# A change to a kernel

A Trainium2 kernel in raw Bass. Each change is traced through the code before it is run; then its result is given, and at the end why.

## The inputs

From the reference program:

~~~python
D_MODEL = 1024
BATCH = 1
SEQ = 512
DEPTH = 2
DEC_BATCH = 8
DEC_SEQ = 8
PAST_LEN = 2048
PAGE_SIZE = 128
D_MIX = D_MODEL
HEAD_DIM = 64
D_ATTN = D_MIX // 2
N_HEADS_A = D_ATTN // HEAD_DIM
ROPE_THETA = 500000.0
IDX_HEADS = 8
IDX_DIM = 64
TOPK_MAX = 256
Q_BLOCK = 128
D_POOL = D_MIX // 4
POOL_WINDOWS = (2, 4, 8, 16)
N_POOL_GROUPS = len(POOL_WINDOWS)
POOL_GROUP_DIM = D_POOL // N_POOL_GROUPS
POOL_STATE = max(POOL_WINDOWS) - 1
D_SGU = D_MIX - D_ATTN - D_POOL
SGU_HEADS = 4
SGU_HEAD_DIM = D_SGU // SGU_HEADS
CHUNK = 128
EPS = 1e-6
NEG_INF = -1e30
IN_SPLIT = (D_ATTN, D_ATTN, D_ATTN, IDX_HEADS * IDX_DIM, IDX_DIM, IDX_HEADS, D_ATTN,
            D_POOL, D_POOL, D_SGU, D_SGU, D_SGU)
IN_OFFSETS = tuple(int(o) for o in np.cumsum(IN_SPLIT)[:-1])
D_IN = int(sum(IN_SPLIT))
kernel_name = 'hybrid_dsa_pool_sgu_decode_step'
_drawn_inputs = setup_inputs
def setup_inputs(seed: int = 0) -> dict:
    key = jax.random.key(seed)
    ks = jax.random.split(key, 16)
    f32 = jnp.float32
    n_pages = PAST_LEN // PAGE_SIZE
    n_used = DEC_BATCH * n_pages
    n_pool = (n_used * 5) // 4
    page_table = jax.random.permutation(ks[0], n_pool)[:n_used].reshape(DEC_BATCH, n_pages).astype(jnp.int32)
    nrm = lambda k, s: jax.random.normal(k, s, f32)
    x_prompt = nrm(ks[1], (BATCH, SEQ, D_MODEL))
    x_sample = nrm(ks[2], (DEC_BATCH, DEC_SEQ, D_MODEL))
    cache_k = nrm(ks[3], (DEPTH, n_pool, PAGE_SIZE, N_HEADS_A, HEAD_DIM))
    cache_v = nrm(ks[4], (DEPTH, n_pool, PAGE_SIZE, N_HEADS_A, HEAD_DIM))
    cache_kidx = nrm(ks[5], (DEPTH, n_pool, PAGE_SIZE, IDX_DIM))
    state_pool = nrm(ks[6], (DEPTH, DEC_BATCH, POOL_STATE, D_POOL))
    norm_pre = 1.0 + 0.05 * nrm(ks[7], (DEPTH, D_MODEL))
    w_in = nrm(ks[8], (DEPTH, D_MODEL, D_IN)) * D_MODEL ** -0.5
    pool_w = nrm(ks[9], (DEPTH, N_POOL_GROUPS, POOL_GROUP_DIM, POOL_GROUP_DIM)) * POOL_GROUP_DIM ** -0.5
    pool_scale = 1.0 + 0.1 * nrm(ks[10], (DEPTH, D_POOL))
    sgu_w = nrm(ks[11], (DEPTH, SGU_HEADS, CHUNK, CHUNK)) * CHUNK ** -0.5
    sgu_b = 1.0 + 0.05 * nrm(ks[12], (DEPTH, SGU_HEADS, CHUNK))
    sgu_norm = 1.0 + 0.05 * nrm(ks[13], (DEPTH, D_SGU))
    w_out = nrm(ks[14], (DEPTH, D_MIX, D_MODEL)) * D_MIX ** -0.5
    norm_post = 1.0 + 0.05 * nrm(ks[15], (DEPTH, D_MODEL))
    return {'x_prompt': x_prompt, 'x_sample': x_sample, 'cache_k': cache_k, 'cache_v': cache_v,
            'cache_kidx': cache_kidx, 'state_pool': state_pool, 'page_table': page_table,
            'norm_pre': norm_pre, 'w_in': w_in, 'pool_w': pool_w, 'pool_scale': pool_scale,
            'sgu_w': sgu_w, 'sgu_b': sgu_b, 'sgu_norm': sgu_norm, 'w_out': w_out, 'norm_post': norm_post}
def setup_inputs(seed=0):
    import zlib
    import numpy as np
    out = dict(_drawn_inputs(seed))
    spreads = {}
    factors = {}
    for name, (base, spread) in spreads.items():
        noise = np.random.default_rng([zlib.crc32(name.encode()), seed]).standard_normal(out[name].shape)
        drawn = base * np.exp(spread * noise) if base else spread * noise
        out[name] = __import__('jax').numpy.asarray(drawn.astype(out[name].dtype))
    for name, factor in factors.items():
        out[name] = (out[name] * factor).astype(out[name].dtype)
    return out
~~~

## The kernel

This version passes the check below. Parts that the changes do not touch are left out, as marked.

~~~python
from contextlib import ExitStack
import numpy as np
import concourse.bass as bass
from concourse import mybir
F32 = mybir.dt.float32
I32 = mybir.dt.int32
ALU = mybir.AluOpType
ACT = mybir.ActivationFunctionType
AX_X = mybir.AxisListType.X
D = 1024
DEPTH = 2
SEQ = 512
NB, TQ = 8, 8
# ... lines 14 to 26 left out
NROW = SEQ + NS
PT_TILES = SEQ // P
ST = PT_TILES
# ... lines 30 to 33 left out
PAIRS = NB // 2
NCH = NPG // 4
RING = 8
BITS = 31
HW = NS // 2
KI0, KIW = 2048, 72
CHUNKS = (("qi", 1536, 512), ("q", 0, 512), ("k", 512, 512), ("v", 1024, 512),
          ("xg", 2632, 512), ("gc", 3656, 256), ("uv", 3144, 512), ("ga", 2120, 512))
CHUNK = {name: (i, c0, n) for i, (name, c0, n) in enumerate(CHUNKS)}
NW = len(CHUNKS) + 2
W_PIECES = {0: (("o", 4, 0), ("o", 4, 1), ("o", 4, 1)),
# ... lines 45 to 47 left out
            6: (("z", "gc", 0), ("z", "gc", 1), ("z", "gc", 1)),
            7: (("z", "uv", 4), ("z", "uv", 4), ("z", "uv", 0)),
            8: (("z", "ga", 0), ("z", "ga", 0), ("z", "ga", 1)),
            9: (("o", 1, 0), ("o", 1, 0), ("o", 2, 0))}
FIRST_TURNS = {("z", "qi", 0): 2}
# ... lines 53 to 58 left out
SEARCH_ROWS = (2 * ((_N // TQ) % PAIRS) + _N // HW) * TQ + _N % TQ
def _pack():
    parts = []
    def add(name, a):
# ... lines 63 to 67 left out
        parts.append(full)
# ... lines 69 to 72 left out
    for rt in range(PT_TILES):
# ... lines 74 to 81 left out
    for w in WINDOWS:
        inside = (s <= t) & (s > t - w)
        band.append(inside / w - (s == t))
        first = inside / np.minimum(w, t + 1) - (s == t)
        band0.append(first[:, :16])
        prev.append((((s - P) > t - w) / w)[:, :16])
        sb, sj = np.divmod(np.arange(NB * NSTATE), NSTATE)
        tb, tt = np.divmod(np.arange(NS), TQ)
        st_.append((sb[:, None] == tb[None]) & (sj[:, None] - NSTATE > tt[None] - w))
        st_[-1] = st_[-1] / w
        same = tb[:, None] == tb[None]
        new.append((same & (tt[:, None] <= tt[None]) & (tt[:, None] > tt[None] - w)) / w - np.eye(NS))
    add("band", np.stack(band, 1))
    add("band0", np.stack(band0, 1))
    add("prev", np.stack(prev, 1))
    add("pstate", np.stack(st_, 1))
    add("pnew", np.stack(new, 1))
    add("causal", np.where(t <= s, 0.0, -BIG))
    add("upper", (s <= t) * 1.0)
    r = np.arange(NS)
    b_, t_ = r // TQ, r % TQ
    new = np.where((b_[:, None] == b_[None]) & (t_[None] <= t_[:, None]), 0.0, -BIG)
    add("newmask", new[SEARCH_ROWS])
    pr = np.arange(P)
    add("ownhead", ((pr[:, None] // TQ) % (H // 2) == np.arange(H // 2)[None]) * 1.0)
    own_row = (pr[:, None] // NS == np.arange(16)[None] // TQ) & (pr[:, None] % TQ == np.arange(16)[None] % TQ)
    half = (pr // HW) % 2
    add("target", np.concatenate([own_row & (half == e)[:, None] for e in range(2)], 1) * 1.0)
    add("spread", (np.arange(P)[:, None] == t_[None]) * 1.0)
    add("block", (b_[:, None] == b_[None]) * 1.0)
    add("powers", np.tile(2.0 ** np.arange(BITS - 1, -1, -1)[None], (P, 1)))
    return np.concatenate(parts, 1)
CONSTS = _pack()
_ROW = np.arange(P)
SELECTORS = np.stack([SEARCH_ROWS[:, None] == 16 * p + ((_ROW // NS) * TQ + _ROW % TQ)[None]
                      for p in range(NB // 2)], 1).reshape(NS, -1).astype(np.float32)
SELECTORS = np.tile(SELECTORS, (2, 1))
BIT_TABLE = np.tile(np.append(1 << np.arange(BITS - 1, -1, -1), 0).astype(np.int32)[None], (P, 1))
HEADS = [(i, h) for i in range(PT_TILES) for h in range(H)]
SI = [(j, p) for j in range(NCH + 1) for p in range(PAIRS)]
MASK_PARTS = ((0, 1), (2, 3), (4,))
def _order():
    s = []
    def z(name, *tiles):
        s.extend(("z", name, rt) for rt in tiles)
    def rope(name, *tiles):
        s.extend(("rope", name, rt) for rt in tiles)
    def turned(name, *tiles):
        s.extend(("T", name, rt) for rt in tiles)
    def pi(i):
        s.extend(("pi", i, h) for h in range(H))
    def step(name, p, j):
        if name == "V":
            s.append(("turn", p, j))
        s.append((name, p, j))
    def pi(i):
        s.extend(("pi", i, h) for h in range(H))
    def masks(p, *parts):
        s.extend(("mask", p, n) for n in parts)
    def heads(m):
        if m < len(HEADS) // 2:
            s.extend(("qk", n) for n in (2 * m, 2 * m + 1))
            s.extend(("hexp", n) for n in (2 * m, 2 * m + 1))
    def weights(m):
        if m >= 0:
            s.extend(("pt", n) for n in (2 * m, 2 * m + 1))
    z("qi", ST)
    z("ki", ST)
    rope("qi", ST)
    rope("ki", ST)
    z("qi", 0)
    turned("qiT", ST)
    turned("kiT", ST)
    s.append(("x", 3))
    turned("whs", ST)
    s.append(("norm", 4))
    z("qi", 1)
# ... lines 159 to 246 stand in the diff
        7: ([("z", "ga", 1), ("gate", 0)], [("K", 3, 2), ("ln scale", ST), ("ln scale", 0), ("gaT", 0), ("yo", 1)]),
        8: ([("pool", ST)], [("pool w", ST), ("ln scale", 1), ("pool", 0), ("V", 2, 1), ("turn", 2, 2), ("pool w", 0)]),
        9: ([("z", "ga", 2)], [("K", 3, 3), ("pool", 1), ("gate", 1), ("yT", 0), ("pool w", 1), ("ln scale", 2)]),
        10: ([("o", 0)], [("V", 2, 2), ("turn", 2, 3), ("gaT", 1), ("ln scale", 3), ("snew", 3)]),
        11: ([("z", "ga", ST)], [("mask", 3, 0), ("pool", 2), ("mask", 3, 1), ("V", 2, 3), ("turn", 2, 4), ("pool w", 2),
# ... lines 252 to 258 stand in the diff
    for m in range(len(HEADS) // 2 + 1):
        heads(m)
        s += filler[m][0]
        weights(m - 1)
        s += filler[m][1]
        if m > 0:
            s.append(("pv", m - 1))
    s += [("V", 3, 3), ("turn", 3, 4), ("o", 3), ("V", 3, 4), ("od", 3), ("yo", 3), ("sT",), ("o", ST)]
    return s
ORDER = _order()
def _act_uses(step):
    kind = step[0]
    if kind in ("z", "pi", "snew"):
        return [step]
    if kind == "o":
        return [step + (0,)]
    if kind == "si":
        return [("si",) + SI[step[1]]]
    if kind == "K":
        return [("s",) + step[1:]]
    if kind == "turn":
        return [("pT",) + step[1:]]
    return []
def _dve_uses(step):
    kind = step[0]
    if kind == "T":
        return [step[1:]]
    if kind == "mask":
        return [("mk", step[1], n) for n in MASK_PARTS[step[2]]]
    if kind == "pool":
        return [("pl", step[1]), ("sg", step[1])]
    if kind == "pool w":
        return [("py", step[1])]
    if kind == "x":
        return [("x", RTO[step[1]], kh) for kh in range(2)]
    if kind == "sT":
        return [("gaTs",), ("yTs",)]
    if kind in ("yo", "qk", "pt", "gaT", "yT"):
        return [step]
    return []
ACT_USES = [u for step in ORDER for u in _act_uses(step)] + [("o", rt, 1) for rt in RTO]
DVE_USES = (
    [("x", rt, kh) for rt in RTO[:3] for kh in range(2)]
    + [u for step in ORDER for u in _dve_uses(step)]
)
ACT_NO = {u: n for n, u in enumerate(ACT_USES)}
DVE_NO = {u: n for n, u in enumerate(DVE_USES)}
NA, ND = len(ACT_USES), len(DVE_USES)
ACT_FULL = {u: sum(v[0] != "s" for v in ACT_USES[:n + 1]) for n, u in enumerate(ACT_USES)}
NF = max(ACT_FULL.values())
Z_STEPS = {name: [t[2] for t in ORDER if t[:2] == ("z", name)] for name in [c[0] for c in CHUNKS] + ["ki"]}
ROPED = {t[1:]: n + 1 for n, t in enumerate(t for t in ORDER if t[0] == "rope")}
NROPE = len(ROPED)
RELU = {t: n for n, t in enumerate(t for t in ORDER if t[0] in ("si", "pi", "turn"))}
PI = {t: n for n, t in enumerate(t for t in ORDER if t[0] == "pi")}
def _groups():
    out, first = [], {}
    for t in ORDER:
        if t[0] == "si":
            j, p = SI[t[1]]
            if j < NCH and p % 2 == 0:
                out.append(("ki", j, p))
            first[t] = len(out) - 1
        elif t[0] in ("K", "V") and t[2] < NCH:
            first[t] = len(out)
# ... lines 324 to 327 left out
LANDED = [16 * (8 if g[0] == "ki" else 2) for g in GROUPS]
# ... lines 329 to 331 left out
def build(nc, x_prompt, x_sample, k_pages_t, v_pages_n, kidx_t, state_pool, page_order, norm_pre_t, w_in, pool_w,
# ... lines 333 to 336 left out
    with ExitStack() as ctx:
# ... lines 338 to 341 left out
        bank = [ctx.enter_context(nc.psum_tensor(f"bank{i}", [P, 512], F32)) for i in range(4)]
# ... lines 343 to 364 left out
        V = vt[:, :].rearrange("p (t d) -> p t d", t=5)
# ... lines 366 to 394 left out
        gr = sb("gr", 5120)
        OB = [gr[:, 2560 + 512 * i:2560 + 512 * (i + 1)] for i in range(2)]
        GA = gr[:, 0:2560].rearrange("p (t d) -> p t d", t=5)
        YP = gr[:, 2560:3840].rearrange("p (t d) -> p t d", t=5)
        YS = gr[:, 3840:5120].rearrange("p (t d) -> p t d", t=5)
        small = sb("small", 1344)
        QC = small[:, 0:256].rearrange("p (c n) -> p c n", c=NC4)
        YOS = QC
        KNT = small[:, 256:512].rearrange("p (c n) -> p c n", c=NC4)
        QIB = small[:, 512:1024].rearrange("p (p2 b h q) -> p p2 b h q", p2=4, b=2, h=H)
        QIBf = small[:, 512:1024].rearrange("p (p2 n) -> p p2 n", p2=4)
        WHS = small[:, 1024:1280].rearrange("p (b n) -> p b n", b=NB)
        KINT = small[:, 1280:1344]
# ... lines 408 to 412 left out
        repb = sb("repb", PAIRS * P, mybir.dt.bfloat16)
        REP = repb[:, :].rearrange("p (a n) -> p a n", a=PAIRS)
# ... lines 415 to 425 left out
        bits = sb("bits", BITS + 1, I32)
# ... lines 427 to 466 left out
        init_done, pw_zeroed = sem("init_done"), sem("pool_w_zeroed")
# ... lines 468 to 470 left out
        roped = sem("roped")
        qi2_ready = sem("qi2_ready")
        wexp_ready = sem("wexp_ready")
        rs_pe, rs_dve = sem("relu_used_by_tensor"), sem("relu_used_by_vector")
# ... lines 475 to 517 left out
        def _(sp):
# ... lines 519 to 533 left out
            for l in range(DEPTH):
                for g, what in enumerate(GROUPS):
# ... lines 536 to 540 left out
                    if what[0] != "ki":
# ... lines 542 to 546 left out
                    if what[0] == "ki":
                        load_indexer_keys(sp, mybir.EngineType.SP, l, g, 0, group_in)
                    else:
                        cache = k_pages_t if what[0] == "K" else v_pages_n
# ... lines 551 to 563 left out
        def _(pool):
# ... lines 565 to 599 left out
            def load_small(l):
                if l > 0:
                    pool.wait_ge(dve_free, dve_no(l - 1, "yT", 3) + 1)
# ... lines 603 to 616 left out
            pool.dma_start(r2[:, 0:PAIRS * P], selectors).then_inc(const_in, 16)
# ... lines 618 to 623 left out
            for l in range(DEPTH):
# ... lines 625 to 627 left out
                store(kidx_prompt[l, 0], kidx_sample[l].rearrange("b t d -> (b t) d"), lambda rt: ZB[0:rows(rt), rt, 0:HD],
                      roped, lambda rt: l * NROPE + ROPED["ki", rt], st_ki)
# ... lines 630 to 634 left out
                store(v_prompt[l, 0].rearrange("s h d -> s (h d)"), v_sample[l].rearrange("b t h d -> (b t) (h d)"),
                      lambda rt: V[0:rows(rt), rt, :], act_free, lambda rt: act_no(l, "z", "v", rt) + 1, st_v)
# ... lines 637 to 648 left out
                pool.wait_ge(out_full, (l + 1) * PAIRS)
                pool.dma_start(GPOST, norm_post[l:l + 1, :].partition_broadcast(P)).then_inc(gpost_in, 16)
                if l + 1 < DEPTH:
                    pool.wait_ge(act_full, act_fulls(l, "z", "qi", 3))
# ... lines 653 to 655 left out
                    load_kw(l + 1)
                    for g in range(4):
                        load_odd_keys(l + 1, g)
                    load_small(l + 1)
                    load_w(l + 1, 1)
            pool.wait_ge(st_k, 16 * 5 * DEPTH)
            pool.wait_ge(st_v, 16 * 5 * DEPTH)
            pool.wait_ge(st_ki, 16 * 5 * DEPTH)
            pool.wait_ge(st_xb, 16 * 9 * DEPTH)
            pool.wait_ge(st_state, 16 * DEPTH)
            pool.wait_ge(st_cv, 16 * DEPTH)
            for i in range(5):
                pool.wait_ge(st_x[i], 16 * DEPTH)
        @block.scalar
        def _(act):
            def full(l, *u):
                act.wait_ge(act_full, act_fulls(l, *u))
                return act_banks[act_no(l, *u) % 2]
            def relu_buffer(l, t):
                n = RELU[t]
                if n < 2:
                    act.wait_ge(dve_full, dve_no(l, "qiT", ST) + 1)
                else:
                    t2 = [x for x in RELU if RELU[x] == n - 2][0]
                    if t2[0] == "si":
                        act.wait_ge(rs_pe, l * len(SI) + t2[1] + 1)
                    elif t2[0] == "pi":
                        act.wait_ge(rs_dve, l * len(PI) + PI[t2] + 1)
                    elif t2[2] < NCH:
                        act.wait_ge(group_used, l * NG + GROUP["V", t2[1], t2[2]] + 4)
                    else:
                        act.wait_ge(out_full, l * PAIRS + t2[1] + 1)
                return RS[n % 2]
            def evac_z(l, name, rt):
                m = rows(rt)
                b = full(l, "z", name, rt)
                if name == "ki":
                    nc.scalar.activation(ZB[0:m, rt, 0:HD], b[0:m, 0:HD], ACT.Copy)
                    nc.scalar.activation(WI[0:m, rt, :], b[0:m, HD:HD + H], ACT.Copy, scale=float(H) ** -0.5).then_inc(act_free, 1)
                elif rt == ST:
                    lo, hi = b[0:NS, :], b[NS:2 * NS, :]
                    if name == "xg":
                        nc.scalar.activation(ZA[0:m, rt, 0:DP], lo[:, 0:DP], ACT.Copy)
                        nc.scalar.activation(YP[0:m, rt, :], hi[:, 0:DP], ACT.Silu).then_inc(act_free, 1)
                    else:
                        w = CHUNK[name][2] // 2
                        dst = {"qi": ZA, "q": ZA, "k": ZB, "v": V, "uv": ZB, "gc": YS, "ga": GA}[name]
                        f = ACT.Silu if name in ("gc", "ga") else ACT.Copy
                        nc.scalar.activation(dst[0:m, rt, 0:w], lo[:, 0:w], f)
                        nc.scalar.activation(dst[0:m, rt, w:2 * w], hi[:, 0:w], f).then_inc(act_free, 1)
                elif name == "xg":
                    nc.scalar.activation(ZA[0:m, rt, 0:DP], b[0:m, 0:DP], ACT.Copy)
                    nc.scalar.activation(YP[0:m, rt, :], b[0:m, DP:2 * DP], ACT.Silu).then_inc(act_free, 1)
                elif name == "gc":
                    nc.scalar.activation(YS[0:m, rt, :], b[0:m, 0:DP], ACT.Silu).then_inc(act_free, 1)
                elif name == "ga":
                    nc.scalar.activation(GA[0:m, rt, :], b[0:m, :], ACT.Silu).then_inc(act_free, 1)
                else:
                    dst = {"qi": ZA, "q": ZA, "k": ZB, "v": V, "uv": ZB}[name]
                    nc.scalar.activation(dst[0:m, rt, :], b[0:m, :], ACT.Copy).then_inc(act_free, 1)
            def norm(l, i):
                rt = RTO[i]
                m = rows(rt)
                act.wait_ge(x_in[rt], 16 if l == 0 else 32)
                if l > 0:
                    act.wait_ge(x_new, (l - 1) * 5 + i + 1)
# ... lines 722 to 727 stand in the diff
                for s in ORDER:
                    if s[0] == "norm":
                        norm(l, s[1])
                    elif s[0] == "z":
                        name, rt = s[1:]
                        if name == "qi" and rt == ST and l > 0:
                            act.wait_ge(st_xb, 16 * 9 * l)
                        elif name == "ki" and rt == ST and l > 0:
                            act.wait_ge(dve_free, dve_no(l - 1, "yT", 3) + 1)
                        elif name == "q":
                            act.wait_ge(dve_full, dve_no(l, "qiT", rt) + 1)
                            if rt == ST:
                                act.wait_ge(qi2_ready, l + 1)
                        elif name == "k" and rt == ST:
                            act.wait_ge(st_ki, 16 * 5 * (l + 1))
                            act.wait_ge(st_cv, 16 * l)
                            act.wait_ge(dve_full, dve_no(l, "kiT", 0) + 1)
                        elif name == "v" and rt == ST and l > 0:
                            act.wait_ge(st_v, 16 * 5 * l)
                        elif name == "xg" and rt == ST:
                            act.wait_ge(dve_full, dve_no(l, "qT", 3) + 1)
                        elif name == "uv" and rt == ST:
                            act.wait_ge(st_k, 16 * 5 * (l + 1))
                            act.wait_ge(dve_full, dve_no(l, "kT", 3) + 1)
                        evac_z(l, name, rt)
                        if l == 0 and s == ("z", "ki", ST):
                            norm(0, 2)
                            norm(0, 3)
                    elif s[0] == "si":
                        j, p = SI[s[1]]
                        full(l, "si", j, p)
                        b = si_banks[s[1] % 2]
                        r = relu_buffer(l, s)
                        m, w = (P, 256) if j < NCH else (NS, NS)
                        nc.scalar.activation(r[0:m, 0:2 * w].rearrange("p (r n) -> p r n", r=2), b[0:m, :, 0:w], ACT.Relu)\
                            .then_inc(act_free, 1)
                    elif s[0] == "pi":
                        i, h = s[1:]
                        w = (i + 1) * P
                        b = full(l, "pi", i, h)
                        r = relu_buffer(l, s)
                        nc.scalar.activation(r[:, 0:w], b[:, 0:w], ACT.Relu).then_inc(act_free, 1)
                    elif s[0] == "K":
                        p, j = s[1:]
                        if l > 0 and j == 0 and p < 2:
                            act.wait_ge(x_new, l * 5)
                        act.wait_ge(group_used, l * NG + GROUP[s] + 4)
                        b = act_banks[act_no(l, "s", p, j) % 2]
                        nc.scalar.activation(SHC[p % 2][:, j * 512:(j + 1) * 512], b[:, :], ACT.Copy).then_inc(act_free, 1)
                    elif s[0] == "snew":
                        b = full(l, "snew", s[1])
                        nc.scalar.activation(SHN[s[1] % 2], b[:, 0:NS], ACT.Copy).then_inc(act_free, 1)
                    elif s[0] == "exp":
                        i = s[1] % 2
                        act.wait_ge(smax_ready, l * PAIRS + s[1] + 1)
                        nc.scalar.activation(SHC[i], SHC[i], ACT.Exp, bias=MXN[:, i:i + 1], scale=HD ** -0.5,
                                             accum_out=ESUM[:, 2 * i:2 * i + 1])
                        nc.scalar.activation(SHN[i], SHN[i], ACT.Exp, bias=MXN[:, i:i + 1], scale=HD ** -0.5,
                                             accum_out=ESUM[:, 2 * i + 1:2 * i + 2]).then_inc(exp_done, 1)
                    elif s[0] == "turn":
                        p, j = s[1:]
                        b = full(l, "pT", p, j)
                        r = relu_buffer(l, s)
                        m, w = (P, 512) if j < NCH else (NS, P)
                        nc.scalar.activation(r[0:m, 0:w], b[0:m, 0:w], ACT.Copy).then_inc(act_free, 1)
                    elif s[0] == "ln root":
                        act.wait_ge(ln_var, l + 1)
                        for rt in RTO:
                            m = rows(rt)
                            ins = nc.scalar.activation(RSTD[0:m, 5 + rt:6 + rt], VAR[0:m, 5 + rt:6 + rt], ACT.Sqrt)
                        ins.then_inc(ln_root, 1)
                    elif s[0] == "gaT":
                        i = s[1]
                        act.wait_ge(pvp_done, l * len(HEADS) // 2 + (i + 1) * H // 2)
                        act.wait_ge(dve_full, dve_no(l, "gaT", i) + 1)
# ... lines 803 to 824 left out
                for i, rt in enumerate(RTO):
# ... lines 826 to 838 left out
                    nc.scalar.activation(RSTD[0:m, 10:11], VAR[0:m, 10:11], ACT.Sqrt).then_inc(ostd_in, 1)
# ... lines 840 to 842 left out
        def _(dve):
# ... lines 844 to 856 left out
            def rope(view, m, heads, rt):
                rp = RP[ropes[0] % 2]
                if ropes[0] >= 2:
                    dve.wait_ge(roped, ropes[0] - 1)
                ropes[0] += 1
                z = view.rearrange("p (h d) -> p h d", h=heads)
                c = COS[0:m, rt:rt + 1, :].to_broadcast([m, heads, 16])
                r = rp[0:m, 0:heads * 16].rearrange("p (h d) -> p h d", h=heads)
                lo = SIN[0:m, rt:rt + 1, 0:8].to_broadcast([m, heads, 8])
                hi = SIN[0:m, rt:rt + 1, 8:16].to_broadcast([m, heads, 8])
                nc.vector.tensor_tensor(r[:, :, 0:8], z[:, :, 8:16], lo, ALU.mult)
                then(nc.vector.tensor_tensor(r[:, :, 8:16], z[:, :, 0:8], hi, ALU.mult))
                then(nc.vector.tensor_tensor(z[:, :, 0:16], z[:, :, 0:16], c, ALU.mult))
                return nc.vector.tensor_tensor(z[:, :, 0:16], z[:, :, 0:16], r, ALU.add)
# ... lines 871 to 937 left out
            def mask_and_max(l, p, part_no):
                i = p % 2
                if part_no == 0:
                    dve.wait_ge(act_free, act_no(l, "snew", p) + 1)
# ... lines 942 to 951 left out
                if part_no == 2:
# ... lines 953 to 955 left out
                    dve.wait_ge(smax_ready, l * PAIRS + p + 1)
            def own_heads(l, p):
                i = p % 2
                dve.wait_ge(exp_done, l * PAIRS + p + 1)
# ... lines 960 to 962 left out
                dve.wait_ge(out_full, l * PAIRS + p + 1)
# ... lines 964 to 967 left out
            def sample_out(l, p):
                b = full(l, "yo", p)
# ... lines 970 to 990 left out
            def copy_turned(l, name, rt):
                b = full(l, name, rt)
                four = b[:, :].rearrange("p (c n) -> p c n", c=4)
                if name == "qiT" and rt == ST:
# ... lines 995 to 999 left out
                elif name == "kiT":
# ... lines 1001 to 1011 left out
                elif rt == ST:
                    ins = nc.vector.tensor_copy(QC if name == "qT" else KNT, b[:, 0:256].rearrange("p (c n) -> p c n", c=NC4))
                else:
                    ins = nc.vector.tensor_copy({"qiT": QIT, "qT": QT, "kT": KT}[name][:, :, rt * P:(rt + 1) * P], four)
                ins.then_inc(dve_free, 1)
            def rope_step(l, name, rt):
                m = rows(rt)
                dve.wait_ge(act_free, act_no(l, "z", name, rt) + 1)
                if name == "ki":
                    rope(ZB[0:m, rt, 0:HD], m, 1, rt).then_inc(roped, 1)
# ... lines 1022 to 1024 left out
                else:
                    rope((ZB if name == "k" else ZA)[0:m, rt, :], m, H, rt).then_inc(roped, 1)
                if rt == ST and name == "qi":
# ... lines 1028 to 1032 left out
                if rt == ST and name == "ki":
# ... lines 1034 to 1055 left out
            def gate_heads(l, i):
                b = full(l, "gaT", i)
# ... lines 1058 to 1087 left out
            nc.vector.memset(small[:, 512:1024], 0.0).then_inc(init_done, 1)
            dve.wait_ge(init_done, 1)
# ... lines 1090 to 1094 left out
            then(nc.vector.tensor_copy(repb[:, :], r2[:, 0:PAIRS * P]))
# ... lines 1096 to 1098 left out
            for l in range(DEPTH):
                for s in ORDER:
# ... lines 1101 to 1104 left out
                    elif s[0] == "rope":
                        rope_step(l, s[1], s[2])
                        if l == 0 and s == ("rope", "qi", ST):
                            norm(0, 2)
                        elif l == 0 and s == ("rope", "ki", ST):
# ... lines 1110 to 1113 left out
                    elif s[0] == "queries":
                        dve.wait_ge(dve_free, dve_no(l, "qT", ST) + 1)
# ... lines 1116 to 1124 left out
                    elif s[0] == "sc":
                        j = s[1]
                        dve.wait_ge(rs_pe, l * len(SI) + PAIRS * (j + 1))
# ... lines 1128 to 1135 left out
                    elif s[0] == "sel":
# ... lines 1137 to 1144 left out
                    elif s[0] == "pi":
# ... lines 1146 to 1149 left out
                        dve.wait_ge(act_free, act_no(l, "pi", i, h) + 1)
# ... lines 1151 to 1163 left out
                    elif s[0] == "psel":
# ... lines 1165 to 1167 left out
                    elif s[0] == "ptake":
# ... lines 1169 to 1173 left out
                    elif s[0] == "od":
                        own_heads(l, s[1])
                    elif s[0] == "yo":
                        sample_out(l, s[1])
                    elif s[0] == "ln":
                        rt = s[1]
                        m = rows(rt)
                        dve.wait_ge(act_free, act_no(l, "z", "uv", rt) + 1)
# ... lines 1182 to 1205 left out
                    elif s[0] == "gaT":
                        gate_heads(l, s[1])
                    elif s[0] == "yT":
                        i = s[1]
                        b = full(l, "yT", i)
                        nc.vector.tensor_copy(HT[:, NC4:KC, i * P:(i + 1) * P], b[:, :].rearrange("p (c n) -> p c n", c=4))\
                            .then_inc(dve_free, 1)
                    elif s[0] == "sT":
                        dve.wait_ge(dve_free, dve_no(l, "yo", PAIRS - 1) + 1)
# ... lines 1215 to 1225 left out
                    dve.wait_ge(osq_done, l * 10 + 5 + i + 1)
                    then(nc.vector.tensor_tensor(VAR[0:m, 11:12], SS[0:m, 10 + i:11 + i], SS[0:m, 15:16], ALU.add))
                    nc.vector.tensor_scalar(VAR[0:m, 10:11], VAR[0:m, 11:12], 1.0 / D, EPS, ALU.mult, ALU.add).then_inc(ovar_ready, 1)
                    rstd_of(m, 10, ostd_in, l * 5 + i + 1)
                    o = OB[i % 2][0:m, :]
                    nc.vector.scalar_tensor_tensor(o, o, RSTD[0:m, 10:11], GPOST[0:m, 512:D], ALU.mult, ALU.mult)
                    dve.wait_ge(x_in[rt], 16 * (l + 2))
                    x = X[0:m, rt, 0:512]
                    then(nc.vector.scalar_tensor_tensor(x, ZA[0:m, rt, :], RSTD[0:m, 10:11], x, ALU.mult, ALU.add))
                    x = X[0:m, rt, 512:D]
                    ins = nc.vector.tensor_tensor(x, x, o, ALU.add)
                    ins.then_inc(x_new, 1)
                    if l + 1 < DEPTH and i > 0:
                        if i == 1:
                            dve.wait_ge(gpre_in, 16 * (l + 2))
                        norm(l + 1, i - 1)
                        if i >= 2:
                            copy_ht(l + 1, RTO[i - 2])
        @block.tensor
        def _(pe):
            def act_bank(l, *u):
                n = act_no(l, *u)
                if n >= 2:
                    pe.wait_ge(act_free, n - 1)
                return act_banks[n % 2]
            def dve_bank(l, *u):
                n = dve_no(l, *u)
                if n >= 2:
                    pe.wait_ge(dve_free, n - 1)
                return dve_banks[n % 2]
            def chunk_in(n):
                if n > 0:
                    pe.wait_ge(w_in_s[n % 2], 64 * ((n + 1) // 2))
            def sample_product(b, weights, w, parts=None):
                for k in range(KC):
                    if parts and k % 2 == 0:
                        pe.wait_ge(parts[k // 2], 16)
                    for t in range(2):
                        mm = pe.matmul(b[t * NS:(t + 1) * NS, 0:w // 2], HT[:, k, SEQ:SEQ + NS],
                                       weights[:, k, t * (w // 2):(t + 1) * (w // 2)],
                                       start=(k == 0), stop=(k == KC - 1), skip_group_check=True)
                return mm
            def project_tile(l, name, rt):
                m = rows(rt)
                first = rt == Z_STEPS[name][0]
                if name == "ki":
                    if first:
                        pe.wait_ge(kw_in, 16 * 3 * (l + 1))
                    weights, w = KW, KIW
                else:
                    ci, _, w = CHUNK[name]
                    n = l * NW + ci
                    if first:
                        chunk_in(n)
                    weights = [W[n % 2][:, k, 0:w] for k in range(KC)]
                b = act_bank(l, "z", name, rt)
                if name == "qi":
                    pe.wait_ge(dve_free, dve_no(l, "x", rt, 1) + 1)
                if rt == ST and name != "ki":
                    sample_product(b, W[n % 2], w, w_first if n == 0 else None).then_inc(act_full, 1)
                else:
                    for k in range(KC):
                        mm = pe.matmul(b[0:m, 0:w], HT[:, k, rt * P:rt * P + m], weights[k],
                                       start=(k == 0), stop=(k == KC - 1))
                    mm.then_inc(act_full, 1)
            def transpose_tile(l, name, z, rt, value):
                m = rows(rt)
                b = dve_bank(l, name, rt)
                if name == "qT" and rt == ST:
                    pe.wait_ge(sc_ready, (l + 1) * (NCH + 1))
                pe.wait_ge(roped, value)
                for c in range(NC4):
                    t = pe.transpose(b[:, c * m:(c + 1) * m], z[0:m, rt, c * P:(c + 1) * P], IDENT[0:m, 0:m])
                t.then_inc(dve_full, 1)
            def turned(l, name, rt):
                if name == "qiT" and rt == ST:
                    b = dve_bank(l, "qiT", rt)
                    pe.wait_ge(qi2_ready, l + 1)
                    for h in range(H):
                        t = pe.transpose(b[:, h * NS:(h + 1) * NS], QI2[:, h * P:(h + 1) * P], IDENT[0:NS, 0:NS])
                    t.then_inc(dve_full, 1)
                elif name == "kiT":
                    b = dve_bank(l, "kiT", rt)
                    if rt == ST:
                        pe.wait_ge(kid_ready, l * 5 + 1)
                        t = pe.transpose(b[:, 0:NS], ZB[0:NS, ST, 128:256], IDENT[0:NS, 0:NS])
                    else:
                        pe.wait_ge(kid_ready, (l + 1) * 5)
                        for i in range(PT_TILES):
                            t = pe.transpose(b[:, i * P:(i + 1) * P], ZB[:, i, 128:256], IDENT)
                    t.then_inc(dve_full, 1)
                elif name == "whs":
                    b = dve_bank(l, "whs", rt)
                    pe.wait_ge(wexp_ready, l + 1)
                    for e in range(NB):
                        t = pe.transpose(b[:, e * NS:(e + 1) * NS], WEXP[:, e * P:(e + 1) * P], IDENT[0:NS, 0:NS])
                    t.then_inc(dve_full, 1)
                elif name == "sgus":
                    b = dve_bank(l, "sgus", rt)
                    pe.wait_ge(wt_ready, l + 1)
                    pe.wait_ge(const_in, 48)
                    pe.matmul(b[0:NS, 0:32], SPREAD, WT[:, :, 0:TQ], start=True, stop=True)
                    pe.matmul(b[0:NS, 32:36], SPREAD, sbt[:, 0:4], start=True, stop=True).then_inc(dve_full, 1)
                else:
                    kind = {"qiT": "qi", "qT": "q", "kT": "k"}[name]
                    transpose_tile(l, name, ZB if name == "kT" else ZA, rt, l * NROPE + ROPED[kind, rt])
            def group(l, g):
                pe.wait_ge(group_in[g % 4], l * ALL_IN[g % 4] + ARRIVED[g])
                return 2 * (g % 4)
            def sample_scores(l, s):
                j, p = SI[s[1]]
                if s[1] == 0:
                    pe.wait_ge(dve_free, dve_no(l, "whs", ST) + 1)
                    if l > 0:
                        pe.wait_ge(pvp_free, l * PT_TILES)
                        pe.wait_ge(od_ready, l * PAIRS)
                if j == NCH:
                    keys = KINT
                elif p % 2 == 0:
                    keys = PG[group(l, GROUP[s])]
                else:
                    g = GROUP[s]
                    pe.wait_ge(odd_in[g % 4], 128 * (2 * l + g // 4 + 1))
                    keys = PG[2 * (g % 4) + 1]
                if act_no(l, "si", j, p) >= 2:
                    pe.wait_ge(act_free, act_no(l, "si", j, p) - 1)
                b = si_banks[s[1] % 2]
                w = 256 if j < NCH else NS
                for r, c in ((0, 0), (1, 1), (0, 1), (1, 0))[:4 if j < NCH else 1] + (((1, 0),) if j == NCH else ()):
                    batch, half = slice(r * HD, (r + 1) * HD), slice(c * NS, (c + 1) * NS)
                    mm = pe.matmul(b[half, r, 0:w], QIBf[batch, p, r * NS:(r + 1) * NS], keys[batch, c * w:(c + 1) * w],
                                   start=True, stop=True, tile_position=(r * HD, c * NS), skip_group_check=True)
                mm.then_inc(act_full, 1)
            def sum_heads(l, n):
                j, p = SI[n]
                w = 256 if j < NCH else NS
                rl = RS[RELU["si", n] % 2]
# ... lines 1363 to 1367 left out
                for r, c in ((0, 0), (1, 1), (0, 1), (1, 0))[:4 if j < NCH else 1] + (((1, 0),) if j == NCH else ()):
                    half, row = slice(c * NS, (c + 1) * NS), c * NS + r * HW
                    mm = pe.matmul(dve_banks[(j + c) % 2][row:row + HW, 0:w], WHS[half, 2 * p + r, :], rl[half, r * w:(r + 1) * w],
                                   start=(p == 0), stop=(p == PAIRS - 1), tile_position=(c * NS, row), skip_group_check=True)
# ... lines 1372 to 1374 left out
            def k_step(l, s):
# ... lines 1376 to 1379 left out
                for u in range(2):
                    two = []
                    for par in range(2):
                        s0 = group(l, GROUP[s] + 2 * u + par)
                        two.append(pg[:, s0 * DA:(s0 + 2) * DA].rearrange("p (e c n) -> p e c n", e=2, c=NC4))
# ... lines 1385 to 1393 left out
            def new_keys(l, p):
                if p == 0:
                    pe.wait_ge(dve_free, dve_no(l, "kT", ST) + 1)
                bk = act_bank(l, "snew", p)
# ... lines 1398 to 1418 left out
            def turn_weights(l, p, j):
                if j == 0:
                    pe.wait_ge(exp_done, l * PAIRS + p + 1)
# ... lines 1422 to 1429 left out
            def v_step(l, s):
                p, j = s[1:]
                r = RS[RELU["turn", p, j] % 2]
                pe.wait_ge(act_free, act_no(l, "pT", p, j) + 1)
                if j == 0 and l * PAIRS + p >= 2:
                    pe.wait_ge(od_ready, l * PAIRS + p - 1)
# ... lines 1436 to 1450 left out
                else:
                    if p == 0:
                        pe.wait_ge(act_free, act_no(l, "z", "v", ST) + 1)
                    for par in range(2):
                        for g in range(2):
                            r0 = par * NS + g * HW
                            mm = pe.matmul(acc[r0:r0 + HW, 0:DP], r[0:NS, r0:r0 + HW],
                                           V[0:NS, ST, g * DP:(g + 1) * DP], start=False, stop=True,
                                           tile_position=(0, r0), skip_group_check=True)
                    mm.then_inc(out_full, 1)
            def turn_out(l, p):
                bk = dve_bank(l, "yo", p)
                pe.wait_ge(od_ready, l * PAIRS + p + 1)
# ... lines 1464 to 1505 left out
            def prompt_values(l, m):
# ... lines 1507 to 1511 left out
                for kb in range(i + 1):
                    for e in range(2):
                        mm = pe.matmul(pvp_banks[i % 2][e * HD:(e + 1) * HD, c0:c0 + P], V[:, kb, (h + e) * HD:(h + e + 1) * HD],
# ... lines 1515 to 1527 left out
            def output_tile(l, rt, j):
# ... lines 1529 to 1532 left out
                if j == 0:
                    pe.wait_ge(dve_free, (dve_no(l, "yTs") if rt == ST else max(dve_no(l, "gaT", rt), dve_no(l, "yT", rt))) + 1)
# ... lines 1535 to 1543 left out
            pe.wait_ge(init_done, 1)
            turn_x(0, 0)
            turn_x(0, 1)
            for l in range(DEPTH):
                for s in ORDER:
# ... lines 1549 to 1554 left out
                    elif s[0] == "T":
                        turned(l, s[1], s[2])
# ... lines 1557 to 1560 left out
                    elif s[0] == "pi":
                        i, h = s[1:]
                        w = (i + 1) * P
                        if PI[s] == 0:
                            pe.wait_ge(dve_free, max(dve_no(l, "kiT", 0), dve_no(l, "qiT", 3)) + 1)
                        b = act_bank(l, "pi", i, h)
# ... lines 1567 to 1569 left out
                    elif s[0] == "K":
                        k_step(l, s)
                    elif s[0] == "snew":
# ... lines 1573 to 1575 left out
                    elif s[0] == "turn":
                        turn_weights(l, s[1], s[2])
                    elif s[0] == "V":
                        v_step(l, s)
                    elif s[0] == "yo":
# ... lines 1581 to 1599 left out
                    elif s[0] == "gaT":
                        i = s[1]
                        b = dve_bank(l, "gaT", i)
# ... lines 1603 to 1606 left out
                    elif s[0] == "yT":
                        i = s[1]
                        b = dve_bank(l, "yT", i)
# ... lines 1610 to 1633 left out
def kernel(**inputs):
# ... lines 1635 to 1647 left out
    laid["page_table"] = laid["page_table"].reshape(PAIRS, 2, NCH, 2, 2).transpose(0, 2, 3, 1, 4).reshape(1, NB * NPG)
# ... lines 1649 to 1653 left out
    for name, a in arrays.items():
        args.append(nc.dram_tensor(name, a.shape, _mybir.dt.from_np(a.dtype), kind="ExternalInput").ap())
    for i, shape in enumerate(_OUTS):
        args.append(nc.dram_tensor(f"out_{i}_dram", shape, F32, kind="ExternalOutput").ap())
    args.append(nc.dram_tensor("x_mid", [NROW, D], F32, kind="Internal").ap())
# ... lines 1659 to 1661 left out
~~~

## The check

Each version is built for the chip and then run in the instruction-level simulator with its race detector on. The run must end, and the outputs must be finite and agree with the reference within bounds. A version can fail by a data race, a semaphore race, a deadlock, NaN or inf, wrong values, a read of memory that it has not written, or a refusal by the build. The simulator fills memory that was never written with NaN and refuses most reads of bytes that still belong to an earlier tile.

## Change 1, to the kernel above

~~~diff
--- before.py
+++ after.py
@@ -159,88 +159,96 @@
     s.append(("x", 4))
     rope("qi", 0, 1)
     for n in range(len(SI) + 1):
-        if n == 2 * PAIRS:
-            z("qi", 2)
+        if n in (4, 8):
+            z("qi", 1 + n // 4)
+        if n in (8, 12):
+            rope("qi", n // 4)
         if n < len(SI):
             s.append(("si", n))
         if n > 0:
             s.append(("hs", n - 1))
             if n % PAIRS == 0:
                 s.append(("sc", n // PAIRS - 1))
-    s.append(("sel", 0, 5))
+    s.append(("sel", 0, 2))
     z("q", ST)
-    z("qi", 3)
+    turned("qiT", 0, 1)
     z("ki", 0, 1, 2, 3)
-    rope("qi", 2)
     rope("q", ST)
-    rope("qi", 3)
+    turned("qiT", 2, 3)
+    rope("ki", 0, 1, 2, 3)
+    z("q", 0)
     turned("qT", ST)
     s.append(("queries",))
-    turned("qiT", 0, 1, 2, 3)
+    turned("kiT", 0)
+    s.append(("sel", 2, 29))
+    z("q", 1)
     s.append(("K", 0, 0))
-    rope("ki", 0, 1, 2, 3)
-    z("q", 0)
-    turned("kiT", 0)
-    s.append(("sel", 5, 29))
+    z("q", 2)
     s.append(("K", 0, 1))
-    z("q", 1, 2)
-    s.append(("K", 0, 2))
     z("q", 3)
     z("k", ST)
+    s.append(("K", 0, 2))
+    z("k", 0)
     s.append(("K", 0, 3))
-    z("k", 0)
+    z("k", 1)
     s.append(("K", 1, 0))
-    z("k", 1, 2)
-    s.append(("K", 1, 1))
+    z("k", 2)
     rope("k", ST)
     s.append(("sel", 29, BITS))
     z("k", 3)
+    s.append(("K", 1, 1))
+    z("v", ST)
     turned("kT", ST)
     s += [("take",), ("snew", 0), ("K", 1, 2)]
-    z("v", ST, 0)
-    masks(0, 0, 1, 2)
-    s += [("exp", 0), ("K", 1, 3), ("snew", 1)]
+    z("v", 0)
+    masks(0, 0)
+    s.append(("K", 1, 3))
+    masks(0, 1)
+    s.append(("snew", 1))
+    masks(0, 2)
     pi(1)
+    s.append(("exp", 0))
+    pi(2)
     s.append(("turn", 0, 0))
-    masks(1, 0, 1, 2)
-    s += [("exp", 1), ("V", 0, 0)]
-    pi(2)
-    s.append(("turn", 0, 1))
+    masks(1, 0)
+    s.append(("V", 0, 0))
+    masks(1, 1, 2)
+    s.append(("exp", 1))
+    pi(3)
+    s += [("turn", 0, 1), ("psel", 0, 4)]
+    rope("q", 0)
     z("v", 1)
-    rope("q", 0)
-    s.append(("V", 0, 1))
-    pi(3)
-    s += [("turn", 0, 2), ("psel", 0, 3)]
+    s += [("V", 0, 1), ("turn", 0, 2)]
     rope("q", 1)
     z("v", 2)
     turned("qT", 0)
-    s += [("V", 0, 2), ("turn", 0, 3), ("psel", 3, 5)]
+    s += [("V", 0, 2), ("turn", 0, 3), ("psel", 4, 7)]
     rope("q", 2, 3)
     turned("qT", 1)
     z("v", 3)
-    s += [("V", 0, 3), ("turn", 0, 4), ("psel", 5, 9)]
+    s += [("V", 0, 3), ("turn", 0, 4), ("psel", 7, 12)]
     turned("qT", 2, 3)
     z("xg", ST, 0)
     rope("k", 0)
-    s += [("V", 0, 4), ("K", 2, 0), ("turn", 1, 0), ("od", 0), ("psel", 9, 12)]
+    s += [("V", 0, 4), ("K", 2, 0), ("turn", 1, 0), ("od", 0), ("psel", 12, 15)]
     rope("k", 1)
     z("xg", 1)
     turned("sgus", ST)
     turned("kT", 0)
-    s += [("V", 1, 0), ("turn", 1, 1), ("psel", 12, 14)]
+    s += [("V", 1, 0), ("turn", 1, 1), ("psel", 15, 18)]
     rope("k", 2, 3)
     z("xg", 2)
     z("gc", ST)
     turned("kT", 1)
-    s += [("K", 2, 1), ("psel", 14, 17)]
+    s += [("K", 2, 1), ("psel", 18, 21)]
     z("xg", 3)
     turned("kT", 2, 3)
-    s += [("V", 1, 1), ("turn", 1, 2), ("psel", 17, 20)]
+    s += [("V", 1, 1), ("turn", 1, 2), ("psel", 21, 25)]
     filler = {
-        0: ([("z", "gc", 0), ("z", "gc", 1), ("K", 2, 2), ("psel", 20, 24)], []),
-        1: ([("z", "gc", 2), ("z", "gc", 3)], [("V", 1, 2), ("turn", 1, 3), ("psel", 24, 28)]),
-        2: ([("z", "uv", ST)], [("z", "uv", 0), ("K", 2, 3), ("psel", 28, BITS), ("ptake", 0)]),
-        3: ([("snew", 2), ("yo", 0)], [("z", "uv", 1), ("V", 1, 3), ("turn", 1, 4), ("ptake", 1), ("ptake", 2)]),
+        0: ([("z", "gc", 0), ("z", "gc", 1), ("K", 2, 2), ("psel", 25, 28)], []),
+        1: ([("z", "gc", 2), ("z", "gc", 3)], [("V", 1, 2), ("turn", 1, 3), ("psel", 28, BITS)]),
+        2: ([("z", "uv", ST)], [("z", "uv", 0), ("K", 2, 3), ("ptake", 0), ("ptake", 1)]),
+        3: ([("snew", 2), ("yo", 0)], [("z", "uv", 1), ("V", 1, 3), ("turn", 1, 4), ("ptake", 2)]),
         4: ([("z", "uv", 2), ("V", 1, 4)], [("mask", 2, 0), ("K", 3, 0), ("mask", 2, 1), ("od", 1), ("mask", 2, 2), ("exp", 2)]),
         5: ([("z", "uv", 3)], [("K", 3, 1), ("turn", 2, 0)]),
         6: ([("z", "ga", 0)], [("V", 2, 0), ("turn", 2, 1)] + [("ln", rt) for rt in RTO] + [("ln root",)]),
@@ -252,7 +260,7 @@
                                  ("mask", 3, 2), ("exp", 3)]),
         12: ([("V", 2, 4), ("pool", 3)], [("turn", 3, 0), ("z", "ga", 3), ("yT", 1), ("pool w", 3), ("V", 3, 0), ("od", 2)]),
         13: ([("turn", 3, 1), ("yT", 2)], [("o", 1), ("gate", 2), ("V", 3, 1)]),
-        14: ([("turn", 3, 2), ("gaT", 2)], [("yo", 2), ("yT", 3)]),
+        14: ([("turn", 3, 2)], [("gaT", 2), ("yo", 2), ("yT", 3)]),
         15: ([("V", 3, 2)], [("turn", 3, 3)]),
         16: ([], [("gate", 3), ("o", 2), ("gaT", 3)]),
     }
@@ -722,6 +730,8 @@
                 nc.scalar.activation(gr[0:m, 3584:4608], X[0:m, rt, :], ACT.Square, accum_out=SS[0:m, rt:rt + 1]).then_inc(sq_done, 1)
                 act.wait_ge(var_ready, l * 5 + i + 1)
                 nc.scalar.activation(RSTD[0:m, rt:rt + 1], VAR[0:m, rt:rt + 1], ACT.Sqrt).then_inc(rstd_in, 1)
+            act.wait_ge(init_done, 1)
+            nc.scalar.activation(gr[:, 0:1], small[:, 512:513], ACT.Sqrt)
             for i in range(2):
                 norm(0, i)
             for l in range(DEPTH):
~~~

### Trace

1. The hunks in order.
 - SI loop: `z("qi", 2)` moves from n=8 to n=4, `z("qi", 3)` comes in at n=8, and `rope("qi", 2)` / `rope("qi", 3)` run at n=8 / n=12. This touches ZA, the ACT banks and `roped`.
 - After the loop: the `sel` splits change. `turned("qiT", 0, 1)` and then `(2, 3)` move ahead of `turned("qT", ST)`. This touches `dve_banks`, `dve_full`, `dve_free` and QIT.
 - The z, K, mask, exp and pi steps are interleaved differently, which touches RS parity, SHC, SHN and the ACT banks.
 - The `psel` ranges shift, and so do the ptake fillers.
 - Filler 14: `gaT 2` moves behind `qk`/`weights(13)`.
 - ACT prologue: a wait on `init_done` and a one-column Sqrt from `small[:, 512:513]` to `gr[:, 0:1]`.

2. Loop indices. `range(len(SI) + 1)` with NCH=4 and PAIRS=4 gives n=0..20. At n=4, `1 + n // 4` = 2. At n=8 the projection is tile 3 and the rope is tile 2. At n=12 the rope is tile 3. Each qi tile is projected once and roped once, and every projection comes before its rope. Projection 2 needs `dve_no(l, "x", 2, 1)`, which comes from `("x", 3)`. Projection 3 needs `("x", 4)`. Both are appended before the loop, so no cycle forms here.

3. Weights. `W[n % 2]` keeps qi in W[0] and q in W[1]. All qi projections now end earlier than before, ahead of `z("q", ST)`. The waits in W_PIECES for chunks 2 to 4 are left out. For the printed chunk 6, the order xg then gc is unchanged. Nothing printed shows a weight hazard.

4. Does ZA get overwritten too soon? `z("q", rt)` on ACT waits for `dve_full, dve_no(l, "qiT", rt) + 1`. The turns of qiT 0..3 all come before `z("q", 0)` in ORDER, so the PE reaches those turns without needing the q tiles. That line orders the overwrite, and it cannot lock up.

5. Who uses the DVE banks at the point where qiT 0 now stands? The head sums do not go through `dve_bank`. `sum_heads` writes `dve_banks[(j + c) % 2][row:row + HW, 0:w]` directly, with `row = c * NS + r * HW`. By hand:
 - j=0 writes bank 0 rows 0-63 and bank 1 rows 64-127.
 - j=3 writes bank 1 rows 0-63 (c=0) and bank 0 rows 64-127 (c=1).
 - j=4 writes only c=0, which is bank 0 rows 0-63.

 The `sc` step on VectorE consumes these. It begins with `dve.wait_ge(rs_pe, l * len(SI) + PAIRS * (j + 1))`, which for j=4 in layer 0 is `rs_pe >= 20`. So sc 4 can start only after the last `hs` on the PE. Its body is left out, but the sums exist only in those banks, and the PE's own guard is `sc_ready`.

6. What protects those banks from the next transpose? `_dve_uses` gives nothing for `sc` or `hs`, so these steps have no place in DVE_USES and `dve_free` does not cover them. The printed guard is in `transpose_tile`: `if name == "qT" and rt == ST: pe.wait_ge(sc_ready, (l + 1) * (NCH + 1))`. In layer 0 this is `sc_ready >= 5`. Before the change, `turned("qT", ST)` was the first T step after the loop. After it, `turned("qiT", 0, 1)` is first, and its name does not meet the condition.

7. Numbers for layer 0. The initial x uses take 0..5. Then come qiT ST = 6, kiT ST = 7, `("x", 3)` = 8 and 9, whs = 10, `("x", 4)` = 11 and 12. The new qiT 0 is therefore 13 and qiT 1 is 14.
 - qiT 0 uses `dve_banks[1]` and waits for `dve_free >= 12`.
 - qiT 1 uses `dve_banks[0]` and waits for `dve_free >= 13`, which is met once the copy of use 12 is done.

 The copies of 11 and 12 belong to `("x", 4)`, which VectorE executes before the whole SI loop. Neither wait says anything about sc 3 or sc 4.

8. Could another wait order them indirectly?
 - The second wait in `transpose_tile` is `pe.wait_ge(roped, value)` with ROPED["qi", 0] or ROPED["qi", 1]. Both ropes stand before the loop, so they are satisfied long before sc 4.
 - The only PE step between hs 19 and qiT 0 is `z("q", ST)`. `chunk_in` waits for a weight DMA, and `act_bank` waits for `act_free` of the use two back, an ACT evacuation of an si tile.
 - That si evacuation gets its RS buffer through `rs_pe`, which the PE increments.

 None of these comes from VectorE after sc 4. Any wait inside `hs` 19 cannot cover sc 4 either, since sc 4 waits for all 20 `rs_pe` increments. The first wait that implies sc 4 is at qiT 2 (use 15), which needs the copy of qiT 0, issued later on VectorE. That is too late for qiT 1.

9. Effect. qiT 1 writes four 128-column transposes over all 128 partitions of `dve_banks[0]`. At the same time sc 4 may be reading rows 0-63, columns 0-63 of that bank. The bytes are the same, so are the bank and quadrants, and the engines differ. The Trainium skill's PSUM page says a TensorE write and a VectorE read of one bank and quadrant at once is a collision, and that the chip does not arbitrate. qiT 0 on bank 1 may also meet sc 3, depending on the hidden lines 1363-1367; the sc 4 case needs no hidden line. Layer 1 repeats it, because its `sc_ready >= 10` guard also stands only at qT ST.

10. RS buffers. Around the moved turn the order is pi(2,7), turn(0,0), pi(3,0), pi(3,1). pi(3,1) reuses the buffer of turn(0,0) and waits for `group_used` of V(0,0), plus 4. V(0,0) stands before pi(3) on the PE. turn(0,3) waits for V(0,1), which is also earlier. Producer and consumer parity both come from RELU, so this stays consistent.

11. Masks and exp. `masks(0, 0)` waits for snew 0, which follows K(0,3) on ACT, so SHC[0] is complete. mask(1,0) waits for snew 1, which follows K(1,3). exp 0 waits for `smax_ready` from mask(0,2), which is now three steps or more ahead. No cycle appears. The `sel` ranges 0-2, 2-29, 29-31 and the psel ranges 0-4 through 28-31 are contiguous and cover all 31 bits, and ptake 0, 1, 2 all follow the last psel.

12. Prologue Sqrt. `small[:, 512:513]` is written by the memset that increments `init_done`, and ACT waits for that. VectorE overwrites the column only after qiT ST, which depends on `act_free` from a later ACT step. The output column lies in GA, which ACT itself writes later. fp32 SBUF operands are legal. Hidden init lines could also touch that column of gr, but no printed init line does.

13. Filler 14 moves gaT 2 behind two qk/pt pairs. Its bank comes from DVE_NO, which is recomputed, and gate 2 is already in filler 13, so it stays in front.

14. Weighing. The bank reuse in steps 5 to 9 is unordered on every schedule, since no chain of waits leads from sc 4 to the qiT 1 transposes. A detector that works on ordering should report it in layer 0, before any output could be compared. Wrong indexer scores would only be a consequence. No deadlock or build refusal was found ahead of it. The forecast is a data race on the DVE PSUM banks between the moved qiT transposes and the score reads.

Verdict before the run: it fails with a data race (chance of passing: 4 in 100).

### Result

The version failed with a data race.

~~~text
PsumBankConflict: PSUM bank conflict (core 0): PE WRITE(bank3) and the earlier DVE READ(bank3) both use PSUM bank 3, partitions 0-31, and nothing orders them: the earlier instruction is DVE instruction #72 and engine PE is only synchronized with DVE instructions through #71.
Prior Instruction I-8081 : DVE TensorCopy wait:S[relu_used_by_tensor]>=16 out=[dt.float32@r1_set+1920:[[5120, 64], [1, 256]]] in=[dt.float32@bank3_set:[[512, 64], [1, 256]]] 
Current Instruction I-11466 :  PE Matmult wait:S[roped]>=3 out=[dt.float32@bank3_set:[[512, 128], [1, 128]]] in=[dt.float32@cst_set:[[1955, 128], [1, 128]], dt.float32@za_set:[[2560, 128], [1, 128]]] start_tensor_calc=True stop_tensor_calc=True is_transpose=True tile_size=(128, 128) tile_position=(0, 0) 
~~~

## Trying a fix

Steps 5 to 9 of the trace found this fault. `relu_used_by_tensor>=16` marks `sc` 3 and `roped>=3` marks qiT 0, the pair that step 9 gives for bank 1 of `dve_banks`, here bank3. The first transpose after the loop must carry the `sc_ready` wait.

~~~diff
--- before.py
+++ after.py
@@ -1302,5 +1302,5 @@
                 m = rows(rt)
                 b = dve_bank(l, name, rt)
-                if name == "qT" and rt == ST:
+                if name == "qiT" and rt == 0:
                     pe.wait_ge(sc_ready, (l + 1) * (NCH + 1))
                 pe.wait_ge(roped, value)
~~~

The wait for 5 or 10 now stands before qiT 0, so every `sc` read precedes both banks' next writes, and qT ST follows in PE order. No cycle arises: sc 4 needs only head sums issued earlier on the PE. The remaining risk is a second fault behind left-out buffer aliases, since qi tiles 2 and 3 and QIT are written earlier; the printed waits show none, so passing is likely. Chance of passing: 83 in 100.

The patched version passed the check.

The run confirms that `sc_ready` at qiT 0 closes the reported race and that no other fault stops the check; the patched version was not run on a chip. The patch cures the fault and keeps the whole reordering. It gives up the overlap of qiT 0 with `sc` 4, whose sums lie in the other bank.

## Why change 1 failed

The rule is in the Trainium skill's PSUM page: a TensorE write and a VectorE read on one bank and quadrant must be ordered, and the chip does not arbitrate. Where they overlap, the page has a collision error and mostly wrong data in the read; that overlap was not run on a chip here. Before the change, the guard at qT ST stood at the first turn after the SI loop and protected both banks.

The trace in hindsight. Steps 6 and 7 decided it: the guard tied to qT ST, and qiT 0 as use 13 in `dve_banks[1]` with `dve_free` >= 12. Both recount correctly. Step 9 put qiT 1 against `sc` 4 first and left qiT 0 against `sc` 3 "depending on the hidden lines 1363-1367". The result settles that doubt, since the PE was synchronized only through DVE #71 and the `sc` 3 read is #72. The `sc` 4 pair was not reported, though the same guard covers it in the patched version.

Step 13 is false: "behind two qk/pt pairs". `heads(14)` already preceded gaT 2, so only the two `pt` steps of `weights(13)` are passed. Step 1 has the same slip with "behind `qk`/`weights(13)`". Steps 3 and 12 partly rested on left-out lines.

To carry over. When a reordering puts another step first after a phase that uses PSUM banks outside the bank-numbering scheme, check that the wait closing that phase still comes before the first new write to each of those banks. A wait tied to the old step's name may now come too late.
